# A change to a kernel

A Trainium2 kernel in Tile. Each change is traced through the code before it is run; then its result is given, and at the end why.

## The inputs

From the reference program:

~~~python
D_MODEL = 1024
BATCH = 1
SEQ = 512
DEPTH = 2
GRID_W = 64
CTX_LEN = 256
N_MIXERS = 2
BLK = 128
WINDOW = 128
ROPE_BASE = 10000.0
EPS = 1e-6
NEG_INF = -1e30
A_HEADS = 16
A_KV_HEADS = 4
A_GROUP = A_HEADS // A_KV_HEADS
A_HEAD_DIM = 64
A_WIDTH = A_HEADS * A_HEAD_DIM
A_KV_WIDTH = A_KV_HEADS * A_HEAD_DIM
A_IN = A_WIDTH + 2 * A_KV_WIDTH + A_WIDTH
B_HEADS = 16
B_NOPE = 64
B_ROPE = 32
B_V = 64
B_Q_RANK = 256
B_KV_RANK = 128
B_WIDTH = B_HEADS * B_V
B_IN = B_Q_RANK + B_KV_RANK + B_ROPE + B_WIDTH
DEPTH_2 = 1
NA_W = D_MODEL // 2
NA_HEAD_DIM = 64
NA_HEADS = NA_W // NA_HEAD_DIM
NA_KH = 8
NA_KW = 16
ML_W = D_MODEL // 2
ML_HEADS = 4
ML_HEAD_DIM = ML_W // ML_HEADS
MIX_W = NA_W + ML_W
ML_CHUNK = 64
CONV_W = 5
IN_SPLITS = (NA_W,) * 4 + (ML_W,) * 5 + (ML_HEADS,) * 4
IN_W = 4 * NA_W + 5 * ML_W + 4 * ML_HEADS
_drawn_inputs = setup_inputs
def setup_inputs(seed=0):
    out = dict(first_inputs(seed))
    for name, value in second_inputs(seed + 1).items():
        if name != "x":
            out[name + "_2"] = value
    return out
def setup_inputs(seed=0):
    import zlib
    import numpy as np
    out = dict(_drawn_inputs(seed))
    spreads = {}
    factors = {'norm_g_0': 8.0,
     'ada_b_0': 3.476,
     'a_sinks_0': 8.0,
     'norm_g_1': 8.0,
     'ada_b_1': 4.908,
     'b_q_norm_1': 8.0,
     'b_kv_norm_1': 8.0,
     'final_g': 2.801,
     'b_ada_2': 4.155,
     'norm_w_2': 2.695,
     'conv_b_2': 58.921,
     'rpb_2': 8.0,
     'ml_norm_w_2': 3.666}
    for name, (base, spread) in spreads.items():
        noise = np.random.default_rng([zlib.crc32(name.encode()), seed]).standard_normal(out[name].shape)
        drawn = base * np.exp(spread * noise) if base else spread * noise
        out[name] = __import__('jax').numpy.asarray(drawn.astype(out[name].dtype))
    for name, factor in factors.items():
        out[name] = (out[name] * factor).astype(out[name].dtype)
    return out
~~~

## The kernel

This version passes the check below. Parts that the changes do not touch are left out, as marked.

~~~python
from collections import deque
from contextlib import ExitStack
from itertools import chain, islice
import numpy as np
import concourse.bass as bass
import concourse.tile as tile
from concourse import mybir
from concourse._compat import with_exitstack
F32 = mybir.dt.float32
F32R = mybir.dt.float32r
I32 = mybir.dt.int32
AF = mybir.ActivationFunctionType
ALU = mybir.AluOpType
AX = mybir.AxisListType
PSUM = bass.MemoryType.PSUM
DRAM = bass.MemoryType.DRAM
P = 128
D = 1024
T = 512
C = 256
TC = T + C
KT = D // P
EPS = 1e-6
NEG = -1e30
MAGIC = float(0x5F3759DF)
URGENT = 300
NWL = 4
YB = (6, 5, 6, 4)
ADA0 = (1, 1, 1, 0, 1, 1, 1, 6)
WOP = 600
ADA1 = (0, 2, 2, 2, 1, 2, 2, 1)
U1 = (0, 0, 0, 1, 1, 1, 1, 0)
BH = ((4, 0), (0, 1), (2.6, 10.4))
AH = ((2, 2, 0, 0, 0, 0), (0, 0, 0, 2, 1, 1))
V_G0, V_B0, V_G1, V_B1, V_G2, V_B2, V_C, V_CC, V_C2 = 0, 8, 32, 40, 64, 72, 96, 104, 112
NV1 = 120
U_BIN, U_CB, U_CW, U_ML, U_QN, U_KN = 0, 36, 44, 84, 88, 90
NV2 = 91
def fv(ap):
    return ap.bitcast(F32)
@with_exitstack
def hybrid_dit_kernel(ctx: ExitStack, tc: tile.TileContext, A: dict, out: bass.AP):
    nc = tc.nc
    V, S, G, PE = nc.vector, nc.scalar, nc.gpsimd, nc.tensor
    cp = ctx.enter_context(tc.tile_pool(name="cp", bufs=1))
    sb = ctx.enter_context(tc.tile_pool(name="sb", bufs=2))
    ps = ctx.enter_context(tc.tile_pool(name="ps", bufs=2, space=PSUM))
    dr = ctx.enter_context(tc.tile_pool(name="dr", bufs=1, space=DRAM))
    yb = [YB[0]]
    spaces, home = {}, {}
    def open_space(name, tags, side="left"):
        st = ExitStack()
        pool = st.enter_context(tc.tile_pool(name=name, bufs=2, side=side, reuse_waits="tile"))
        spaces[name] = (st, [tag for tag, n, bufs in tags])
        for tag, n, bufs in tags:
            assert tag not in home, tag
            home[tag] = pool
            pool.tile([P, n], F32, tag=tag, name=f"{name}_{tag}", bufs=bufs)
    def close_space(*names):
        for name in names:
            st, tags = spaces.pop(name)
            st.close()
            for tag in tags:
                del home[tag]
    n_ = [0]
    def t_(shape, dt, tag, bufs=None, pool=sb):
        n_[0] += 1
        return pool.tile(list(shape), dt, tag=tag, name=f"{tag}_{n_[0]}", bufs=bufs)
    def w_(shape, dt, tag, bufs=None):
        return t_(shape, dt, tag, bufs, home[tag])
    scores = {}
    def open_scores(single):
        if scores:
            scores.pop("st").close()
        scores["st"] = st = ExitStack()
        scores["pool"] = st.enter_context(tc.tile_pool(name=f"ps{single}", bufs=2, space=PSUM))
    def spt():
        return t_([P, 1024], F32, "s", 2, scores["pool"])
    def sp1():
        return t_([P, 512], F32, "s1", 4, scores["pool"])
    def tpt(shape=(P, 512)):
        return t_(shape, F32, "t", 2, ps)
    def opt(shape=(P, 512)):
        return t_(shape, F32, "o", 1, ps)
    wide = [2, 0]
    def acc(shape=(P, 512)):
        wide[1] += 1
        ring = ("a", "ao", "asos", "at")[wide[0]]
        turn = ring[wide[1] % len(ring)]
        if turn == "t":
            return tpt(shape)
        if turn == "s":
            return spt()[:, 0:shape[1]]
        return opt(shape) if turn == "o" else t_(shape, F32, "acc", 1, ps)
    def dram(shape, name):
        return dr.tile(list(shape), F32, tag=name, name=name)
    open_scores(0)
    ident = t_([P, P], F32, "ident", 1, cp)
    nc.sync.dma_start(out=ident, in_=A["ident"])
    v1 = t_([P, NV1], F32, "v1", 1, cp)
    v2 = t_([P, NV2], F32, "v2", 1, cp)
    open_space("start", (("vst", P, 2), ("sc", 24, 1), ("x", D, 6), ("adar", D, 8), ("xT", KT * TC, 1), ("y", 512, YB[0])))
    for src, dst, n in (("vec1", v1, NV1), ("vec2", v2, NV2)):
        st = w_([n, P], F32, "vst", 2)
        nc.scalar.dma_start(out=st, in_=A[src])
        pt = tpt((P, P))
        PE.transpose(out=pt[:, 0:n], in_=st, identity=ident[0:n, 0:n])
        V.tensor_copy(out=dst, in_=pt[:, 0:n])
    sel = t_([P, 2 + 2 * P], F32, "sel", 1, cp)
    nc.scalar.dma_start(out=sel, in_=A["sel"])
    sinkb = t_([P, 16], F32, "sinkb", 1, cp)
    nc.scalar.dma_start(out=sinkb, in_=A["sinks"].partition_broadcast(P))
    nsink = t_([P, 16], F32, "nsink", 1, cp)
    sc = w_([P, 24], F32, "sc", 1)
    S.activation(out=sc, in_=v1[:, V_C:V_C + 24], func=AF.Tanh, scale=0.5)
    V.scalar_tensor_tensor(out=sc, in0=sc, scalar=1.0, in1=v1[:, V_C:V_C + 24], op0=ALU.add, op1=ALU.mult)
    cst = t_([P, KT, 16, 2], F32, "cst", 1, cp)
    cst2 = t_([P, KT, 32], F32, "cst2", 1, cp)
    for r in range(2):
        V.tensor_scalar(out=cst[:, :, :, r],
                        in0=sc[:, 8 * r:8 * r + 8].unsqueeze(2).to_broadcast([P, KT, 16]),
                        scalar1=0.5, scalar2=None, op0=ALU.mult)
    V.tensor_scalar(out=cst2, in0=sc[:, 16:24].unsqueeze(2).to_broadcast([P, KT, 32]),
                    scalar1=0.5, scalar2=None, op0=ALU.mult)
# ... lines 125 to 136 left out
        V.tensor_scalar(out=nv, in0=v, scalar1=-0.5, scalar2=None, op0=ALU.mult)
        j = t_([P, n], I32, f"nw_j{n}", 2)
        V.tensor_scalar(out=j, in0=v.bitcast(I32), scalar1=-0.5, scalar2=MAGIC, op0=ALU.mult, op1=ALU.add)
# ... lines 140 to 142 left out
        for _ in range(3):
# ... lines 144 to 151 left out
    def meansq(x, v):
        sq = t_([P, 2], F32, "sq", 6)
        for h in range(2):
            y = w_([P, 512], F32, "y", yb[0])
            S.activation(out=y, in_=x[:, h * 512:h * 512 + 512], func=AF.Square, scale=float(D ** -0.5),
                         accum_out=sq[:, h:h + 1])
        V.tensor_scalar(out=v, in0=sq[:, 0:1], scalar1=sq[:, 1:2], scalar2=EPS, op0=ALU.add, op1=ALU.add)
    def soon(n=URGENT):
        return tc.high_priority(offset=n)
    def copy(e, out, in_):
        if e is S:
            S.copy(out=out, in_=in_)
        else:
            e.tensor_copy(out=out, in_=in_)
    def split_into(hi, lo, src, he=V, le=G):
        copy(he, hi, src)
        le.tensor_tensor(out=lo, in0=src, in1=fv(hi), op=ALU.subtract)
    def raw_w(ap):
        n = ap.shape[1]
        r = []
        for h in range(2):
            t = t_([P, 4, n], F32, "wr", 3)
            nc.sync.dma_start(out=t, in_=ap[512 * h:512 * h + 512].rearrange("(k p) f -> p k f", p=P))
            r.append(t)
        return r
    w_hi, w_lo = [S], [V]
    def raw_c(ap):
        t = t_([P, KT, P], F32, "wr", 3)
        nc.sync.dma_start(out=t, in_=ap.rearrange("(k p) f -> p k f", p=P))
        return t
    def wsplit(src, shape):
        hi = t_(shape, F32R, "wh", 4)
        lo = t_(shape, F32R, "wl", NWL)
        split_into(hi, lo, src, w_hi[0], w_lo[0])
        return hi, lo
    def split_T(raw, late=False):
        hs = {}
        def at(k):
            i = k // 4
            if i not in hs:
                hs[i] = wsplit(raw[:, 4 * i:4 * i + 4, :], [P, 4, P])
            return hs[i][0][:, k % 4, :], hs[i][1][:, k % 4, :]
        if not late:
            at(0), at(4)
        return at
    def split_N(raw, places=None):
        n = raw[0].shape[2]
        qs = []
        for q in range(4):
            src = raw[q // 2][:, 2 * (q % 2):2 * (q % 2) + 2, :]
            if places is None:
                qs.append(wsplit(src, [P, 2, n]))
            else:
                hi, lo = [places[2 * i + q // 2][:, 2 * (q % 2):2 * (q % 2) + 2, :] for i in range(2)]
                split_into(hi, lo, src, w_hi[0], G)
                qs.append((hi, lo))
        return lambda k: (qs[k // 2][0][:, k % 2, :], qs[k // 2][1][:, k % 2, :])
    def follow(a, b):
        tc.add_manual_dep(a.ins, b.ins.name, mybir.DependencyInfo(
            mybir.DependencyClass.NoSync, mybir.DependencyReason.DATA), reason="order")
    behind, gate_mm = deque(), [None]
    def mm3(o, pairs, first=True, last=True):
        n = len(pairs)
        for i, ((ah, al), (bh, bl)) in enumerate(pairs):
            m = PE.matmul(out=o, lhsT=ah, rhs=bh, start=(first and i == 0), stop=False)
            if behind:
                follow(m, behind.popleft())
            PE.matmul(out=o, lhsT=ah, rhs=bl, start=False, stop=False)
            m = PE.matmul(out=o, lhsT=al, rhs=bh, start=False, stop=(last and i == n - 1))
        return m
    class HT:
        def __init__(self, with_ctx):
            self.lat = t_([P, 2, KT, T], F32R, "hT", 1)
            self.ctx = t_([P, 2, KT, C], F32R, "hTc", 1) if with_ctx else None
        def block(self, part, k0, n, b):
            if b < 4:
                return self.lat[:, part, k0:k0 + n, b * P:(b + 1) * P]
            return self.ctx[:, part, k0:k0 + n, (b - 4) * P:(b - 3) * P]
        def toks(self, k, t0, n):
            if t0 < T:
                return tuple(self.lat[:, i, k, t0:t0 + n] for i in range(2))
            return tuple(self.ctx[:, i, k, t0 - T:t0 - T + n] for i in range(2))
    class Fill:
        def __init__(self):
            self.jobs, self.cur, self.nxt = deque(), None, None
        def add(self, key, cost, job):
            self.jobs.append((key, cost, job))
        def _take(self):
            if not self.jobs:
                return None
            key, cost, job = self.jobs.popleft()
            next(job)
            return [key, cost, job]
# ... lines 245 to 257 left out
        def left(self, key):
            total, upto = 0.0, 0.0
            for j in [j for j in (self.cur, self.nxt) if j] + list(self.jobs):
                total += max(j[1], 0.0)
                if key is None or j[0] == key:
                    upto = total
            return upto
        def until(self, key):
            while any(key is None or j[0] == key for j in [j for j in (self.cur, self.nxt) if j] + list(self.jobs)):
                if self.step() is None:
                    break
    def weave(main, total, fill, key):
        rate = fill.left(key) / total
        owed = 0.0
        for c in main:
            owed += c * rate
            while owed > 0:
                f = fill.step()
                if f is None:
                    break
                owed -= f
        fill.until(key)
    def weave_even(main, total, fill, key):
        owed = 0.0
        for c in main:
            owed += fill.left(key) * min(c / max(total, c), 1.0)
            total -= c
            while owed > 0:
                f = fill.step()
                if f is None:
                    break
                owed -= f
        fill.until(key)
    class Ada:
        def __init__(self, l, w_ap, b_ap, stat, bcol, gcol):
            self.w, self.b, self.stat, self.bcol, self.gcol = w_ap, b_ap, stat, bcol, gcol
            self.mod = t_([P, 16, 2], F32, f"mod{l}", 1, cp)
            self.gs = t_([P, 8, 2], F32, f"gs{l}", 1, cp)
        def rows(self, raw):
            n = raw[0].shape[2]
            o = acc((P, n))
            for r in range(2):
                for j in range(4):
                    PE.matmul(out=o[32 * j:32 * j + 32, :], lhsT=self.stat[:, 4 * r + j], rhs=raw[r][:, j, :],
                              start=(r == 0), stop=(r == 1), tile_position=(0, 32 * j))
            R = t_([P, 512], F32, "adaR", 1)
            with soon():
                S.copy(out=R[:, 0:n], in_=o)
            return R
        def cols(self, raw, c0):
            n = raw[0].shape[2] // P
            R = self.rows(raw)
# ... lines 310 to 322 left out
        def cols2(self, raws, p):
# ... lines 324 to 329 left out
            R = t_([P, 512], F32, "adaR", 1)
# ... lines 331 to 345 left out
        def job_cols(self, n):
            raw = raw_w(self.w[:, n * 256:(n + 1) * 256])
            yield 0
            self.cols(raw, n * 256)
            yield 1.5
        def open_gates(self, n_gates):
            self.gates = [t_([P, D], F32, "gate", 2) for _ in range(n_gates)]
            for gt in self.gates:
                V.tensor_copy(out=gt[0:1, 0:1], in_=self.gs[0:1, 7, 0:1])
                nc.scalar.dma_start(out=gt, in_=self.b[2048:3072].partition_broadcast(P))
        def job_gates(self, n):
            raw = raw_w(self.w[:, 2048 + n * 256:2304 + n * 256])
            yield 0
            R = self.rows(raw)
            for r, gt in enumerate(self.gates):
                pg = acc((P, 256))
                PE.matmul(out=pg, lhsT=sel[:, 2 + r * P:2 + (r + 1) * P], rhs=R[:, 0:256], start=True, stop=True)
                g = gt[:, n * 256:n * 256 + 256]
                V.tensor_tensor(out=g, in0=g, in1=pg, op=ALU.add)
            yield 1.5
# ... lines 366 to 383 left out
    def proj_T(w, ht, t0, n, st=None):
        if st is not None:
            return st[:, t0:t0 + n]
        o = acc((P, n))
        gate_mm[0] = mm3(o, [(w(k), ht.toks(k, t0, n)) for k in range(KT)])
        return o
    def proj_N(w, ht, b, n):
        o = acc((P, n))
        mm3(o, [(ht.toks(k, b * P, P), w(k)) for k in range(KT)])
        return o
    def do_rope(x, tab, mask, r0, r1):
        sh = w_([P, T], F32, "sh", 1)
        V.stream_shuffle(out=sh[r0:r1], in_=x, mask=mask)
        G.tensor_tensor(out=sh[r0:r1], in0=sh[r0:r1], in1=tab[r0:r1, 1], op=ALU.mult)
        V.tensor_tensor(out=x, in0=x, in1=tab[r0:r1, 0], op=ALU.mult)
        V.tensor_tensor(out=x, in0=x, in1=sh[r0:r1], op=ALU.add)
    M16 = [i ^ 16 for i in range(32)]
    M8 = [i ^ 8 for i in range(32)]
    SEGS = [(0, T), (T, C)]
# ... lines 403 to 405 left out
        sg = w_([P, sum(n for _, n in segs)], F32, "sg", bufs)
# ... lines 407 to 419 left out
    def x4(i, shape, dt):
        return t_(shape, dt, f"x4{i}", 1)
    def job_wo(store, w_ap, k0):
        if k0 == 2:
            store.clear()
            store["w"] = [None] * 4
        raw = []
        for k in range(k0, k0 + 2):
            raw.append(t_([P, D], F32, "wr", 3))
            nc.sync.dma_start(out=raw[-1], in_=w_ap[k * P:(k + 1) * P, :])
        for i, r in enumerate(raw):
            if k0 == 0:
                store["w"][i] = [wsplit(r[:, h * 512:h * 512 + 512], [P, 512]) for h in range(2)]
            else:
                hi, lo = x4(2 * i, [P, D], F32R), x4(2 * i + 1, [P, D], F32R)
                store["w"][k0 + i] = [(hi[:, h * 512:h * 512 + 512], lo[:, h * 512:h * 512 + 512]) for h in range(2)]
                for h in range(2):
                    split_into(*store["w"][k0 + i][h], r[:, h * 512:h * 512 + 512], S, V if i else G)
        yield 0
    def load_rest(store, w_ap):
        store["raw"] = []
        with soon(WOP):
            for k in range(4, KT):
                for h in range(2):
                    store["raw"].append(w_([P, 512], F32, "wol", 9))
                    nc.sync.dma_start(out=store["raw"][-1], in_=w_ap[k * P:(k + 1) * P, h * 512:h * 512 + 512])
    def split_rest(store, ks):
        with soon(WOP):
            for k in ks:
                store["w"].append([])
                for h in range(2):
                    hi, lo = w_([P, 512], F32R, f"woh{k}", 2), w_([P, 512], F32R, "wol", 9)
                    split_into(hi, lo, store["raw"].pop(0), V if k == 4 else S, G if k == 7 else V)
                    store["w"][k].append((hi, lo))
    def out_proj(w_ap, store, O, nb, gate_of, x_src, done, post, early, between=lambda b: None, final=False,
# ... lines 455 to 458 left out
        w = store["w"]
        def mm(b, c0, o, ks):
            n = o.shape[1]
            for k in ks:
                h, at = divmod(c0, 512)
                mm3(o, [(O.toks(k, b * P, P), [x[:, at:at + n] for x in w[k][h]])], k == 0, k == KT - 1)
# ... lines 465 to 479 left out
        def banks(b):
            if final and b == 2:
                return [(0, opt()), (512, t_([P, 512], F32, "acc", 1, ps))]
            if final and b == 3:
                return [(0, spt()[:, 0:512]), (512, opt()[:, 0:256]), (768, t_([P, 512], F32, "acc", 1, ps)[:, 0:256])]
            o = spt()
            return [(0, o[:, 0:512]), (512, o[:, 512:1024])]
# ... lines 487 to 518 left out
    def put_o(o_dram, O, c, t0, src):
        n = src.shape[1]
        if O is not None:
            split_into(*O.toks(c, t0, n), src, S, G)
        else:
            nc.sync.dma_start(out=o_dram[c * P:(c + 1) * P, t0:t0 + n], in_=src)
    def get_o(o_dram, O, c, stage):
        n = o_dram.shape[1]
        r = stage(n)
        nc.sync.dma_start(out=r, in_=o_dram[c * P:(c + 1) * P, :])
        for t, t0, n in ((O.lat, 0, T), (O.ctx, T, C)):
            if t is not None:
                split_into(t[:, 0, c, :], t[:, 1, c, :], r[:, t0:t0 + n], S, G if c % 2 else V)
    WO = (*((f"woh{k}", 512, 2) for k in range(4, KT)), ("wol", 512, 9))
    x1_d = dram((T, D), "x1_d")
    x2_d = dram((T, D), "x2_d")
    fill = Fill()
    w0 = A["a_w_in_0"]
    KK, VV = {}, []
    un0 = [{} for _ in range(8)]
    def parts_T(w, store):
        st = store["st"] = spt()
        for k in range(0, KT, 2):
            for t0, n in SEGS:
                mm3(st[:, t0:t0 + n], [(w(k + i), ht.toks(k + i, t0, n)) for i in range(2)], k == 0, k + 2 == KT)
            if k == 2:
                w(4)
            if k + 2 < KT:
                yield 0
# ... lines 548 to 584 left out
    X = []
# ... lines 586 to 619 left out
    wide[0] = 1
# ... lines 621 to 644 left out
    O = None
    def open_o(o_dram, stage, n=7):
        nonlocal O
        O = HT(o_dram.shape[1] > T)
        for c in range(n):
            get_o(o_dram, O, c, stage)
    def job_v0():
        wv = split_N(raw_w(w0[:, 1280:1536]))
        yield 0
        for b in range(6):
            o = proj_N(wv, ht, b, 256).rearrange("p (h d) -> p h d", h=4)
            vv = w_([P, 4, 64], F32, "v", 6)
            with soon():
                S.copy(out=vv, in_=o)
            VV.append(vv)
            yield 2.6
    NORM0 = [dict(V=V,G=G,S=S)[x_] for x_ in 'VG']
    CP0 = [dict(V=V,G=G,S=S)[x_] for x_ in 'SV']
    def attend0(c):
        kv = c // 2
        q, kk = un0[c]["q"], KK[kv]
        for bp in range(3):
            op = opt((P, 256))
            pp, keys = [], []
            for bi in range(2):
# ... lines 670 to 684 left out
                for e in range(2):
# ... lines 686 to 692 left out
                    V.tensor_tensor_reduce(out=pt[:, 0:nk], in0=s_[:, c0:c0 + nk], in1=mask0[:, m0:m0 + nk],
                                           scale=-1.0, scalar=nsink[:, h:h + 1], op0=ALU.add, op1=ALU.min,
                                           accum_out=nm[:, e:e + 1])
                    S.activation(out=pt[:, 0:nk], in_=pt[:, 0:nk], func=AF.Exp, scale=-1.0,
# ... lines 697 to 707 left out
            for i, kb in enumerate(order):
# ... lines 709 to 716 left out
                ph = w_([P, 512], F32, "pth", 4)
                copy(CP0[i % len(CP0)], ph[:, 0:2 * n], tt[:, 0:2 * n])
                vt = VV[kb][:, kv]
                for e in range(2):
# ... lines 721 to 732 left out
    def gate0(c):
        while pending and pending[0][0] <= c:
            c_, bp, og = pending.popleft()
            G.tensor_tensor(out=og, in0=og, in1=un0[c_]["sg"][:, bp * 256:bp * 256 + 256], op=ALU.mult)
            put_o(o0_d, O, c_, bp * 256, og)
            if c < 7:
                break
    def normalise(p_, r, n, e):
        if e is G:
            G.tensor_tensor(out=p_, in0=p_, in1=r.to_broadcast([P, n]), op=ALU.mult)
        elif e is S:
            S.mul(out=p_, in_=p_, mul=r)
        else:
            V.tensor_scalar(out=p_, in0=p_, scalar1=r, scalar2=None, op0=ALU.mult)
    def resume(job):
        yield 0
        yield from job
    fill.add("k0", 3.9, resume(first[0]))
    fill.add("q", 3.9, resume(first[1]))
    fill.until("q")
    w_hi[0], w_lo[0] = V, G
    wide[0] = 2
    fill.add("v", 15.6, job_v0())
    wo = {}
    def add_u0(c):
        fill.add(("u", c), 7.8, job_gate_T(un0[c], w0[:, 1536 + P * c:1664 + P * c], ht, SEGS, bufs=3))
    ada_jobs = deque([("a", 1.5, ada1.job_cols(n)) for n in range(8)] + [("g", 1.5, ada0.job_gates(n)) for n in range(4)])
    for c in range(8):
        if c < 7:
# ... lines 762 to 771 left out
        for _ in range(ADA0[c]):
            fill.add(*ada_jobs.popleft())
        fill.add(("end", c), 0, iter([0]))
    fill.until("v")
    wide[0] = 0
    for c in range(8):
        if c == 7:
            open_o(o0_d, lambda n: w_([P, n], F32, "qf", 2), 6)
        weave(attend0(c), 15.6, fill, ("end", c))
    wide[0] = 1
    close_space("at0")
    open_space("lr", (("cq0", 2 * T, 1), ("cq1", 2 * T, 1), ("ckv0", TC, 1), ("ckv1", TC, 1), ("krf", TC, 1)))
# ... lines 784 to 790 left out
    def wide_w(w_ap, n):
        raw, hl = [], []
        for k in range(KT):
            raw.append(w_([P, n], F32, "wal", 9))
            nc.sync.dma_start(out=raw[k], in_=w_ap[k * P:(k + 1) * P, :])
        for k in range(KT):
            hl.append((w_([P, n], F32R, "wah", 8), w_([P, n], F32R, "wal", 9)))
            split_into(*hl[k], raw[k], S, G)
        return lambda k, a=0: (hl[k][0][:, a:], hl[k][1][:, a:])
    wa = []
    def x_src0(b):
        return A["x"][b * P:(b + 1) * P] if b < 4 else A["ctx"][(b - 4) * P:(b - 3) * P]
    def done0(b, xt, v):
        if b < 4:
            nc.scalar.dma_start(out=x1_d[b * P:(b + 1) * P, :], in_=xt)
        norm_T(xt, rsqrt(v[:, 0:1], 1), O, b, ada1, 0 if b < 4 else 1)
    def scale_split(hi, lo, src, col):
        S.mul(out=hi, in_=src, mul=col)
        V.scalar_tensor_tensor(out=lo, in0=src, scalar=col, in1=fv(hi), op0=ALU.mult, op1=ALU.subtract)
    def ranks(b, amid=None):
        a0 = 0 if b < 4 else 256
        n = 416 - a0
        kv = 256 - a0
        o = acc((P, n))
        own = mm3(o, [(O.toks(k, b * P, P), wa[0](k, a0)) for k in range(KT)])
        sq = t_([P, 2], F32, "sqr", 4)
        xn = w_([P, 416], F32, "xn", 1)
        if b < 4:
            S.activation(out=xn[:, 0:256], in_=o[:, 0:256], func=AF.Square, scale=1 / 16.0, accum_out=sq[:, 1:2])
        S.activation(out=xn[:, kv:kv + P], in_=o[:, kv:kv + P], func=AF.Square, scale=float(P ** -0.5),
                     accum_out=sq[:, 0:1])
        m = 2 if b < 4 else 1
        V.tensor_scalar(out=sq[:, 0:m], in0=sq[:, 0:m], scalar1=EPS, scalar2=None, op0=ALU.add)
# ... lines 824 to 826 left out
        V.tensor_scalar(out=xn[:, kv:kv + P], in0=o[:, kv:kv + P], scalar1=rs[:, 0:1], scalar2=None, op0=ALU.mult)
        S.copy(out=xn[:, kv + P:n], in_=o[:, kv + P:n])
        if amid:
            behind.append(own)
            amid()
        pt = tpt()
        for k in range(kv // P + 1):
            tr = PE.transpose(out=pt[:, k * P:(k + 1) * P], in_=xn[:, k * P:(k + 1) * P], identity=ident)
            if amid:
                follow(tr, gate_mm[0])
        PE.transpose(out=pt[0:32, 384:512], in_=xn[:, kv + P:n], identity=ident)
        ts = slice(b * P, (b + 1) * P)
        for k in range(kv // P):
            scale_split(cqT[0][:, k, ts], cqT[1][:, k, ts], pt[:, k * P:(k + 1) * P], qng[:, k:k + 1])
        scale_split(ckvT[0][:, ts], ckvT[1][:, ts], pt[:, kv:kv + P], v2[:, U_KN:U_KN + 1])
        S.copy(out=krf[64:96, ts], in_=pt[0:32, 384:512])
    def last_ranks(b):
        with tc.high_priority(offset=URGENT if b == 5 else 0):
            ranks(b, (lambda: next(ahead[4])) if b == 5 else None)
    grp = {}
    un1 = [{} for _ in range(8)]
    def job_group1(g):
        rq = t_([P, 2, 384], F32, "wr", 3)
        nc.sync.dma_start(out=rq, in_=A["b_w_uq_1"][:, 384 * g:384 * g + 384].rearrange("(k p) f -> p k f", p=P))
        rk = t_([P, 512], F32, "wr", 3)
        nc.sync.dma_start(out=rk, in_=A["b_w_ukv_1"][:, 512 * g:512 * g + 512])
        yield 0
        rq4 = rq.rearrange("p k (h x) -> p k h x", x=96)
        wq = x4(0, [P, 2, 2, 256], F32R)
        wq = [wq[:, i] for i in range(2)]
        split_into(wq[0].rearrange("p k (h x) -> p k h x", x=64), wq[1].rearrange("p k (h x) -> p k h x", x=64),
                   rq4[:, :, :, 0:64])
        wr_ = [t_([P, 2, P], F32R, t, n) for t, n in (("wh", 4), ("wl", NWL))]
        split_into(wr_[0].rearrange("p k (h x) -> p k h x", x=32), wr_[1].rearrange("p k (h x) -> p k h x", x=32),
                   rq4[:, :, :, 64:96])
        wk = [w_([P, 2, 4, 64], F32R, t, 1) for t in ("wkh", "wkl")]
        split_into(wk[0], wk[1], rk.rearrange("p (h t x) -> p t h x", t=2, x=64))
        wkf = [x.rearrange("p t h x -> p t (h x)") for x in wk]
        o = acc()
        mm3(o, [((wr_[0][:, k], wr_[1][:, k]), (cqT[0][:, k], cqT[1][:, k])) for k in range(2)])
        qrf = x4(3, [P, T], F32)
        with soon():
            S.copy(out=qrf, in_=o)
        do_rope(qrf, rope1, M8, 0, P)
        qr = x4(1, [P, 2, T], F32R)
        split_into(qr[:, 0], qr[:, 1], qrf)
        yield 1.3
        vv = w_([P, 6, 256], F32, "v", 2)
        grp[g] = (wq, wkf, qr, vv)
        for b0 in range(0, 6, 2):
            o = acc()
            for b in range(b0, b0 + 2):
                mm3(o[:, (b - b0) * 256:(b - b0 + 1) * 256],
                    [((ckvT[0][:, b * P:(b + 1) * P], ckvT[1][:, b * P:(b + 1) * P]), (wkf[0][:, 1], wkf[1][:, 1]))])
            with soon():
                S.copy(out=vv[:, b0:b0 + 2, :], in_=o.rearrange("p (b f) -> p b f", b=2))
            yield 0.65
    def job_pair1(c):
        yield 0
        g, p2 = divmod(c, 2)
        wq, wkf, qr, vg = grp[g]
        cs = slice(p2 * P, (p2 + 1) * P)
        ks, qs = [], []
        for e in range(2):
            ks.append(KT1[(2 * c + e) % 4])
            q = Q1[0:97, :, (2 * c + e) % 4]
            hq = 2 * p2 + e
            nc.sync.dma_start(out=fv(q[64:96]), in_=fv(qr[32 * hq:32 * hq + 32]))
            qs.append(q)
        o = acc()
        mm3(o, [((wq[0][:, k, cs], wq[1][:, k, cs]), (cqT[0][:, k], cqT[1][:, k])) for k in range(2)])
        with soon():
            for e in range(2):
                S.copy(out=qs[e][0:64, 0, :], in_=o[64 * e:64 * e + 64])
            for e in range(2):
                V.tensor_tensor(out=qs[e][0:64, 1, :], in0=o[64 * e:64 * e + 64], in1=fv(qs[e][0:64, 0, :]),
                                op=ALU.subtract)
        yield 1.3
        for t0, n in SEGS:
            o = acc((P, n))
            mm3(o, [((wkf[0][:, 0, cs], wkf[1][:, 0, cs]), (ckvT[0][:, t0:t0 + n], ckvT[1][:, t0:t0 + n]))])
            kt = [[ks[e][0:64, i, t0:t0 + n] for i in range(2)] for e in range(2)]
            with soon():
                for e in range(2):
                    S.copy(out=kt[e][0], in_=o[64 * e:64 * e + 64])
                for e in range(2):
                    V.tensor_tensor(out=kt[e][1], in0=o[64 * e:64 * e + 64], in1=fv(kt[e][0]), op=ALU.subtract)
            yield 1.0
        un1[c].update(q=qs, k=ks, v=vg[:, :, cs])
    def maxima1(c, marks=None):
        nl = t_([P, 3, 8], F32, "nm8", 2)
        for e in range(2):
            q, k = [u[0:96, 0] for u in (un1[c]["q"][e], un1[c]["k"][e])]
            for b in range(4):
                at = 4 * e + b
                s_ = sp1()
                m = PE.matmul(out=s_, lhsT=q[:, b * P:(b + 1) * P], rhs=k[:, 0:T], start=True, stop=True)
                if marks is not None:
                    marks.append(m)
                V.tensor_reduce(out=nl[:, 0, at:at + 1], in_=s_, axis=AX.X, op=ALU.max, negate=True)
                yield 0.25
                if b % 2:
                    s_ = sp1()
                    for i in range(2):
                        m = PE.matmul(out=s_[:, i * C:(i + 1) * C], lhsT=q[:, (b - 1 + i) * P:(b + i) * P],
                                      rhs=k[:, T:TC], start=True, stop=True)
                    if marks is not None:
                        marks.append(m)
                    V.tensor_reduce(out=nl[:, 1, at - 1:at + 1], in_=s_.rearrange("p (b k) -> p b k", b=2), axis=AX.X,
                                    op=ALU.max, negate=True)
                    yield 0.25
        V.tensor_tensor(out=nl[:, 2], in0=nl[:, 0], in1=nl[:, 1], op=ALU.min)
        yield 0.0
        nt = tpt((P, P))
        PE.transpose(out=nt[0:8, :], in_=nl[:, 2], identity=ident)
        nr = w_([8, 2, P], F32R, "nr", 1)
        split_into(nr[:, 0], nr[:, 1], nt[0:8, :], S, V)
        rows = Q1.rearrange("p i s (b t) -> p i (s b) t", t=P)[96:97, :, 8 * (c % 2):8 * (c % 2) + 8]
        for i in range(2):
            nc.scalar.dma_start(out=fv(rows[:, i]), in_=fv(nr[:, i]))
        yield 0.1
    rope1 = None
    ahead = [job_gate_T(un1[c], w1[:, 416 + P * c:544 + P * c], O, SEGS[:1], bufs=4) for c in range(4)]
    ahead[1:1] = [job_group1(0), job_pair1(0)]
    def between0(b):
        nonlocal rope1
        if b == 4:
            w_hi[0] = S
            open_space("pair1", (("sh", T, 1), ("zb", T, 1), ("sg", T, 4), ("wkh", 512, 1), ("wkl", 512, 1),
                                 ("v", 1536, 2), ("og", T, 1)), "right")
            rope1 = x4(2, [P, 2, T], F32)
            nc.scalar.dma_start(out=rope1, in_=A["ropeB"])
            for j, n in zip(ahead, AH[0]):
                for _ in range(n):
                    next(j)
            do_rope(krf[64:96, 0:T], rope1, M8, 64, 96)
        if b == 5:
            for j, n in zip(ahead, AH[1]):
                for _ in range(n):
                    next(j)
    out_proj(A["a_w_o_0"], wo, O, 6, lambda b: ada0.gates[0 if b < 4 else 1], x_src0, done0, last_ranks,
             lambda: wa.append(wide_w(w1[:, 0:416], 416)), between0)
    ht = O
    close_space("wo0")
    open_space("at1", (("p", 2 * T, 4), ("ac", 2 * T, 1), ("nr", 2 * P, 1), ("kt", 2 * TC, 4)))
    ada1.open_gates(1)
    KT1 = [w_([97, 2, TC], F32R, "kt", 4) for _ in range(4)]
    for i in range(2):
        G.memset(fv(KT1[0][96:97, i, :]), 1.0 - i)
    for t0, n in SEGS:
        ts = slice(t0, t0 + n)
        split_into(KT1[0][64:96, 0, ts], KT1[0][64:96, 1, ts], krf[64:96, ts], S, G)
        for i in (1, 2, 3):
            nc.sync.dma_start(out=fv(KT1[i][64:97, :, ts]), in_=fv(KT1[0][64:97, :, ts]))
    Q1 = t_([P, 2, 4, T], F32R, "hTc", 1)
    def attend1(c):
        u = un1[c]
        vv = u["v"]
        og = w_([P, T], F32, "og", 1)
# ... lines 986 to 989 left out
        def values(kb):
            for e in range(2):
                with tc.high_priority(offset=URGENT * e):
                    m = PE.matmul(out=op[64 * e:64 * e + 64, :], lhsT=vv[:, kb, 64 * e:64 * e + 64],
                                  rhs=pts[kb][:, e * T:(e + 1) * T], start=(kb == 0), stop=(kb == 5),
                                  tile_position=(0, 64 * e))
                if e == 0:
                    tc.add_manual_dep(m.ins, exps[kb].ins.name, mybir.DependencyInfo(
                        mybir.DependencyClass.Sync, mybir.DependencyReason.DATA), reason="both heads")
        for kb in range(6):
            pt = w_([P, 2 * T], F32, "p", 4)
            for e in range(2):
                Q, K = u["q"][e], u["k"][e]
# ... lines 1003 to 1010 left out
            yield 1.4
            if kb == 1 and c < 7:
                fill.until(("pair", c + 1))
                ahead = maxima1(c + 1)
            if kb:
                values(kb - 1)
                yield 0.85
            yield from islice(ahead, 4 if kb == 4 else 3)
        yield from ahead
        values(5)
        yield 0.85
        S.mul(out=og, in_=op, mul=0.5)
        dn = tpt()
        for e in range(2):
            PE.matmul(out=dn[64 * e:64 * e + 64, :], lhsT=ones64, rhs=sm[:, e * T:(e + 1) * T], start=True, stop=True,
                      tile_position=(0, 64 * e))
        for q0 in (0, C):
            V.reciprocal(out=dn[:, q0:q0 + C], in_=dn[:, q0:q0 + C])
        V.tensor_tensor(out=og, in0=og, in1=dn, op=ALU.mult)
        if c == 7 and U1[7]:
            fill.until(("u", 7))
            open_o(o1_d, lambda n: t_([P, n], F32, "wr", 3))
        G.tensor_tensor(out=og, in0=og, in1=u["sg"], op=ALU.mult)
        put_o(o1_d, O, c, 0, og)
    def add_u1(c):
        fill.add(("u", c), 5.2, job_gate_T(un1[c], w1[:, 416 + P * c:544 + P * c], ht, SEGS[:1], bufs=4))
    ada_jobs = deque([("a", 1.5, ada2.job_cols(n)) for n in range(8)] + [("g", 1.5, ada1.job_gates(n)) for n in range(4)])
    us = iter(range(4, 8))
    for i, key in ((0, "u"), (3, "u"), (4, "u"), (1, "grp"), (2, "pair")):
        fill.add(key, 2.0, resume(ahead[i]))
    for c in range(8):
        if c < 7:
            fill.add(("pair", c + 1), 3.3, job_pair1(c + 1))
        for _ in range(U1[c]):
            add_u1(next(us))
        if c == 6 + U1[7]:
            fill.add("wo", 0, job_wo(wo, A["b_w_o_1"], 2))
            fill.add("wo", 0, job_wo(wo, A["b_w_o_1"], 0))
        for _ in range(ADA1[c]):
            fill.add(*ada_jobs.popleft())
        if c % 2 == 0 and c < 6:
            fill.add(("grp", c // 2 + 1), 3.3, job_group1(c // 2 + 1))
        fill.add(("end", c), 0, iter([0]))
    wide[0] = 2
    fill.until("pair")
    wide[0] = 3
    open_scores(1)
    marks = []
    for _ in maxima1(0, marks):
        pass
    behind.extend(marks[1:9])
    for _ in ahead[5]:
        pass
    w_hi[0] = S
    O = None
    for c in range(8):
        if c == 7 and not U1[7]:
            open_o(o1_d, lambda n: t_([P, n], F32, "wr", 3))
        weave_even(attend1(c), 17.3 if c < 7 else 14.4, fill, ("end", c))
    w_hi[0] = V
    wide[0] = 1
    open_scores(2)
    yb[0] = YB[2]
    close_space("at1", "pair1", "lr")
    open_space("wo", WO[::-1])
    open_space("wo1", (("wal", 512, 9), ("wah", 512, 8), ("hf", 512, 2), ("y", 512, YB[2]), ("fg", D, 1), ("bv", 512, 1)), "right")
    w2 = A["w_in_2"]
    bcol = lambda c: v2[:, U_BIN + c:U_BIN + c + 1]
    vnat_d = dram((T, 512), "vnat_d")
    fg = w_([P, D], F32, "fg", 1)
    nc.scalar.dma_start(out=fg, in_=A["final_g"].partition_broadcast(P))
    bv = w_([P, 512], F32, "bv", 1)
    nc.scalar.dma_start(out=bv, in_=A["b_in"][1024:1536].partition_broadcast(P))
    wv = []
    def done1(b, xt, v):
        sq = t_([P, 2], F32, "sq", 6)
        for h in range(2):
            cs = slice(h * 512, h * 512 + 512)
            V.tensor_tensor(out=xt[:, cs], in0=xt[:, cs], in1=fg[:, cs], op=ALU.mult)
            y = w_([P, 512], F32, "y", yb[0])
            S.activation(out=y, in_=xt[:, cs], func=AF.Square, scale=float(D ** -0.5), accum_out=sq[:, h:h + 1])
        vz = t_([P, 1], F32, "vz", 2)
        V.tensor_scalar(out=vz, in0=sq[:, 0:1], scalar1=sq[:, 1:2], scalar2=EPS, op0=ALU.add, op1=ALU.add)
        V.tensor_scalar(out=vz, in0=vz, scalar1=EPS, scalar2=None, op0=ALU.subtract)
        V.scalar_tensor_tensor(out=v[:, 1:2], in0=v[:, 0:1], scalar=EPS, in1=vz, op0=ALU.mult, op1=ALU.add)
# ... lines 1096 to 1101 left out
    def na_values(b):
        o = acc()
        mm3(o, [(O.toks(k, b * P, P), wv[0](k)) for k in range(KT)])
        vf = w_([P, 512], F32, "y", yb[0])
        V.tensor_tensor(out=vf, in0=o, in1=bv, op=ALU.add)
        nc.sync.dma_start(out=vnat_d[b * P:(b + 1) * P, :], in_=vf)
    SO, MV, bmoz = [], [], []
    def job_mv(half, apart=False):
# ... lines 1110 to 1115 left out
        for b in range(4):
            o = proj_N(w, ht, b, 256)
            with soon():
                V.tensor_tensor(out=MV[b][:, 2 * half:2 * half + 2, 0:P], in0=o.rearrange("p (h d) -> p h d", h=2),
                                in1=bmoz[0][:, 256 * half:256 * half + 256].rearrange("p (h d) -> p h d", h=2), op=ALU.add)
            yield 2.6
    def job_o(half):
        w = split_N(raw_w(w2[:, 3584 + 256 * half:3840 + 256 * half]))
        yield 0
        for b in range(4):
            o = proj_N(w, ht, b, 256)
            d = SO[b][:, 256 * half:256 * half + 256]
            zf = w_([P, 256], F32, "zf", 2)
            with soon():
                V.tensor_tensor(out=zf, in0=o, in1=bmoz[1][:, 256 * half:256 * half + 256], op=ALU.add)
            S.activation(out=d, in_=zf, func=AF.Tanh, scale=0.5)
            V.tensor_scalar(out=d, in0=d, scalar1=0.5, scalar2=0.5, op0=ALU.mult, op1=ALU.add)
            yield 2.6
# ... lines 1134 to 1164 left out
    def job_rows():
# ... lines 1166 to 1168 left out
        for i in range(2):
# ... lines 1170 to 1172 left out
            for q, s0 in ((0, 0), (1, 8), (2, 4), (3, 12)):
                G.tensor_copy(out=wz[:, :, 32 * q:32 * q + 4], in_=rg_[:, 4 * i:4 * i + 4, s0:s0 + 4])
            split_into(hl[0], hl[1], wz)
            wgh.append(hl)
        gb = t_([P, 1], F32, "gb", 1, cp)
# ... lines 1178 to 1181 left out
        S.activation(out=pre, in_=o, func=AF.Identity, bias=gb)
        fg_ = w_([64, T], F32, "pth", 2)
        S.copy(out=fg_, in_=pre[64:128])
        la = w_([64, T], F32, "ptl", 2)
        V.scalar_tensor_tensor(out=la, in0=fg_, scalar=-1.0, in1=fg_, op0=ALU.mult, op1=ALU.max)
        S.activation(out=la, in_=la, func=AF.Exp, scale=-1.0)
        S.activation(out=la, in_=la, func=AF.Ln, bias=1.0)
        V.scalar_tensor_tensor(out=fg_, in0=fg_, scalar=0.0, in1=la, op0=ALU.min, op1=ALU.subtract)
        ones = w_([64, T], F32, "qf", 2)
        G.memset(ones, 1.0)
# ... lines 1192 to 1195 left out
        V.tensor_tensor(out=gt_, in0=pre[0:64], in1=Bt, op=ALU.subtract)
# ... lines 1197 to 1199 left out
        V.tensor_tensor(out=Bt, in0=Bt, in1=Mt, op=ALU.add)
        S.activation(out=Bt, in_=Bt, func=AF.Exp, scale=-1.0)
        V.tensor_scalar(out=Mt, in0=Mt, scalar1=-1.0, scalar2=None, op0=ALU.mult)
# ... lines 1203 to 1213 left out
    WIN = [(0, 24), (8, 32), (24, 32), (40, 24)]
    un2 = [{} for _ in range(4)]
    VW = t_([P, 2, 8, P], F32, "hTc", 1)
    def job_nq(c):
# ... lines 1218 to 1220 left out
        qf = w_([P, T], F32, "qf", 2)
        with soon():
            S.activation(out=qf.rearrange("p (j r c) -> p r j c", j=4, r=8),
                         in_=o.rearrange("p (r j c) -> p r j c", r=8, j=4), func=AF.Identity, scale=0.125,
                         bias=qb8[:, c:c + 1])
        q = w_([P, 2, T], F32R, "q", 2)
        for e in range(2):
            a, z = 64 * e, 64 - 64 * e
            split_into(q[a:a + 64, e, :], q[z:z + 64, e, :], qf[a:a + 64], S, V)
        un2[c]["q"] = q
        yield 5.2
    def job_nk(c):
# ... lines 1233 to 1235 left out
        kf = w_([P, T], F32, "qf", 2)
        with soon():
            S.activation(out=kf, in_=o, func=AF.Identity, bias=bcol(4 + c))
        kks = []
        for e in range(2):
            kk = w_([P, 2, T], F32R, "kk", 3)
            a, z = 64 * e, 64 - 64 * e
            split_into(kk[a:a + 64, 0, :], kk[a:a + 64, 1, :], kf[a:a + 64])
            nc.sync.dma_start(out=fv(kk[z:z + 64]), in_=fv(kk[a:a + 64]))
            kks.append(kk)
        yield 5.2
        un2[c]["k"] = kks
    def attend2(c):
# ... lines 1249 to 1266 left out
        for jp in range(2):
            op = opt((P, 256))
            for ji in range(2):
# ... lines 1270 to 1277 left out
                for e in range(2):
# ... lines 1279 to 1283 left out
                    V.tensor_tensor_reduce(out=pt[:, e, 0:nk], in0=so, in1=bmj[:, e].rearrange("p r w -> p (r w)"),
                                           scale=-1.0, scalar=3e38, op0=ALU.add, op1=ALU.min,
                                           accum_out=nm[:, e:e + 1])
                    S.activation(out=pt[:, e, 0:nk], in_=pt[:, e, 0:nk], func=AF.Exp, scale=-1.0,
# ... lines 1288 to 1309 left out
        G.tensor_tensor(out=og, in0=og, in1=un2[c]["sg"], op=ALU.mult)
        put_o(o2_d, O, c, 0, og)
    MQ = [[None] * 4 for _ in range(2)]
# ... lines 1313 to 1325 left out
        S.activation(out=cv, in_=up[:, 0:T], func=AF.Identity, scale=cw(0), bias=v2[:, U_CB + f:U_CB + f + 1])
# ... lines 1327 to 1329 left out
        S.activation(out=th, in_=cv, func=AF.Tanh, scale=0.5)
        V.scalar_tensor_tensor(out=cv, in0=th, scalar=1.0, in1=cv, op0=ALU.add, op1=ALU.mult)
# ... lines 1332 to 1334 left out
        S.mul(out=hi, in_=cv, mul=sc_)
        V.scalar_tensor_tensor(out=lo, in0=cv, scalar=sc_, in1=fv(hi), op0=ALU.mult, op1=ALU.subtract)
        MQ[i][h] = (hi, lo)
        yield 5.2
    def add_conv(h):
        for i in range(2):
            fill.add(("conv", h), 5.2, job_conv(i, h))
    def add_qk(c):
        fill.add(("q", c), 5.2, job_nq(c))
        fill.add(("k", c), 5.2, job_nk(c))
# ... lines 1345 to 1348 left out
    def rows_first():
        next(rows)
        yield 0
        yield next(rows)
# ... lines 1353 to 1361 left out
    wide[0] = 2
    fill.until("rows")
    wide[0] = 0
    O = None
# ... lines 1366 to 1371 left out
    wide[0] = 1
    un3 = [{} for _ in range(4)]
    PM2 = [None] * 4
    def scores2(h):
# ... lines 1376 to 1382 left out
        PM = []
# ... lines 1384 to 1400 left out
    def head2(h):
        fill.until(("mv", h // 2))
        fill.until(("o", h // 2))
        PM = PM2[h]
# ... lines 1405 to 1432 left out
        V.tensor_scalar(out=v4, in0=ba[:, :, 1], scalar1=EPS, scalar2=None, op0=ALU.add)
# ... lines 1434 to 1442 left out
        V.scalar_tensor_tensor(out=om, in0=tt, scalar=mlw[:, h:h + 1], in1=un3[h]["sg"], op0=ALU.mult, op1=ALU.mult)
        put_o(o2_d, O, 4 + h, 0, om)
    def amid(main, n, h):
        for i, c in enumerate(main):
            if i == n:
                finish2(h)
            yield c
    def add_z(h):
        fill.add(("z", h), 5.2, job_gate_T(un3[h], w2[:, 4096 + P * h:4224 + P * h], ht, SEGS[:1],
                                          bcol(32 + h)))
# ... lines 1453 to 1476 left out
    wide[0] = 1
# ... lines 1478 to 1482 left out
    def done2(b, xt, v):
        for h in range(2):
            cs = slice(h * 512, h * 512 + 512)
            G.tensor_tensor(out=xt[:, cs], in0=xt[:, cs], in1=fg[:, cs], op=ALU.mult)
        r = rsqrt(v[:, 0:1], 1)
        for h in range(2):
            cs = slice(h * 512, h * 512 + 512)
            if h:
                V.tensor_scalar(out=xt[:, cs], in0=xt[:, cs], scalar1=r, scalar2=None, op0=ALU.mult)
            else:
                S.mul(out=xt[:, cs], in_=xt[:, cs], mul=r)
            (nc.sync if h else nc.scalar).dma_start(out=out[b * P:(b + 1) * P, cs], in_=xt[:, cs])
# ... lines 1495 to 1498 left out
def _tables():
    def axial(rot):
# ... lines 1501 to 1511 left out
        return np.stack([np.tile(cos, (reps, 1)), np.tile(sn * sgn[:, None], (reps, 1))], axis=1)
# ... lines 1513 to 1554 left out
def kernel(**inputs):
# ... lines 1556 to 1559 left out
    for name, a in _layout(inputs).items():
        arrays[f"in_{name}_dram"] = a
        aps[name] = nc.dram_tensor(f"in_{name}_dram", a.shape, mybir.dt.from_np(a.dtype), kind="ExternalInput").ap()
    out = nc.dram_tensor("out_0_dram", (1, T, D), F32, kind="ExternalOutput").ap()
# ... lines 1564 to 1568 left out
~~~

## The check

Each version is built for the chip and then run in the instruction-level simulator with its race detector on. The run must end, and the outputs must be finite and agree with the reference within bounds. A version can fail by a data race, a semaphore race, a deadlock, NaN or inf, wrong values, a read of memory that it has not written, or a refusal by the build. The simulator fills memory that was never written with NaN and refuses most reads of bytes that still belong to an earlier tile. Tile gives a tile its slot at its first write; tiles of one tag take their slots in the order in which the code first writes them, while other ready work may be reordered; a deadlock over slots is found when the kernel is built.

## Change 1, to the kernel above

~~~diff
--- before.py
+++ after.py
@@ -28,7 +28,7 @@
 YB = (6, 5, 6, 4)
 ADA0 = (1, 1, 1, 0, 1, 1, 1, 6)
 WOP = 600
-ADA1 = (0, 2, 2, 2, 1, 2, 2, 1)
+ADA1 = (2, 1, 2, 2, 1, 2, 1, 1)
 U1 = (0, 0, 0, 1, 1, 1, 1, 0)
 BH = ((4, 0), (0, 1), (2.6, 10.4))
 AH = ((2, 2, 0, 0, 0, 0), (0, 0, 0, 2, 1, 1))
@@ -85,7 +85,7 @@
     wide = [2, 0]
     def acc(shape=(P, 512)):
         wide[1] += 1
-        ring = ("a", "ao", "asos", "at")[wide[0]]
+        ring = ("a", "ao", "asos", "at", "aot")[wide[0]]
         turn = ring[wide[1] % len(ring)]
         if turn == "t":
             return tpt(shape)
@@ -897,7 +897,9 @@
         mm3(o, [((wq[0][:, k, cs], wq[1][:, k, cs]), (cqT[0][:, k], cqT[1][:, k])) for k in range(2)])
         with soon():
             for e in range(2):
-                S.copy(out=qs[e][0:64, 0, :], in_=o[64 * e:64 * e + 64])
+                q_ = S.copy(out=qs[e][0:64, 0, :], in_=o[64 * e:64 * e + 64])
+                if c == 1:
+                    follow(q_, un1[0]["last"])
             for e in range(2):
                 V.tensor_tensor(out=qs[e][0:64, 1, :], in0=o[64 * e:64 * e + 64], in1=fv(qs[e][0:64, 0, :]),
                                 op=ALU.subtract)
@@ -908,11 +910,11 @@
             kt = [[ks[e][0:64, i, t0:t0 + n] for i in range(2)] for e in range(2)]
             with soon():
                 for e in range(2):
-                    S.copy(out=kt[e][0], in_=o[64 * e:64 * e + 64])
+                    last = S.copy(out=kt[e][0], in_=o[64 * e:64 * e + 64])
                 for e in range(2):
                     V.tensor_tensor(out=kt[e][1], in0=o[64 * e:64 * e + 64], in1=fv(kt[e][0]), op=ALU.subtract)
             yield 1.0
-        un1[c].update(q=qs, k=ks, v=vg[:, :, cs])
+        un1[c].update(q=qs, k=ks, v=vg[:, :, cs], last=last)
     def maxima1(c, marks=None):
         nl = t_([P, 3, 8], F32, "nm8", 2)
         for e in range(2):
@@ -935,12 +937,14 @@
                     V.tensor_reduce(out=nl[:, 1, at - 1:at + 1], in_=s_.rearrange("p (b k) -> p b k", b=2), axis=AX.X,
                                     op=ALU.max, negate=True)
                     yield 0.25
-        V.tensor_tensor(out=nl[:, 2], in0=nl[:, 0], in1=nl[:, 1], op=ALU.min)
+        with soon():
+            V.tensor_tensor(out=nl[:, 2], in0=nl[:, 0], in1=nl[:, 1], op=ALU.min)
         yield 0.0
         nt = tpt((P, P))
         PE.transpose(out=nt[0:8, :], in_=nl[:, 2], identity=ident)
         nr = w_([8, 2, P], F32R, "nr", 1)
-        split_into(nr[:, 0], nr[:, 1], nt[0:8, :], S, V)
+        with soon():
+            split_into(nr[:, 0], nr[:, 1], nt[0:8, :], S, V)
         rows = Q1.rearrange("p i s (b t) -> p i (s b) t", t=P)[96:97, :, 8 * (c % 2):8 * (c % 2) + 8]
         for i in range(2):
             nc.scalar.dma_start(out=fv(rows[:, i]), in_=fv(nr[:, i]))
@@ -1038,6 +1042,8 @@
     us = iter(range(4, 8))
     for i, key in ((0, "u"), (3, "u"), (4, "u"), (1, "grp"), (2, "pair")):
         fill.add(key, 2.0, resume(ahead[i]))
+    for _ in range(ADA1[0]):
+        fill.add(*ada_jobs.popleft())
     for c in range(8):
         if c < 7:
             fill.add(("pair", c + 1), 3.3, job_pair1(c + 1))
@@ -1046,21 +1052,27 @@
         if c == 6 + U1[7]:
             fill.add("wo", 0, job_wo(wo, A["b_w_o_1"], 2))
             fill.add("wo", 0, job_wo(wo, A["b_w_o_1"], 0))
-        for _ in range(ADA1[c]):
+        for _ in range(ADA1[c] if c else 0):
             fill.add(*ada_jobs.popleft())
         if c % 2 == 0 and c < 6:
             fill.add(("grp", c // 2 + 1), 3.3, job_group1(c // 2 + 1))
         fill.add(("end", c), 0, iter([0]))
     wide[0] = 2
+    fill.until("grp")
+    wide[0] = 4
+    open_scores(1)
     fill.until("pair")
-    wide[0] = 3
-    open_scores(1)
     marks = []
-    for _ in maxima1(0, marks):
+    first1 = maxima1(0, marks)
+    for _ in islice(first1, 13):
         pass
     behind.extend(marks[1:9])
     for _ in ahead[5]:
         pass
+    fill.until("a")
+    for _ in first1:
+        pass
+    wide[0] = 3
     w_hi[0] = S
     O = None
     for c in range(8):
~~~

### Trace

1. The diff, in order.
 - `ADA1` changes from (0,2,2,2,1,2,2,1) to (2,1,2,2,1,2,1,1): the distribution of the 12 `ada_jobs`.
 - `acc` gains ring 4, `"aot"`: PSUM tags `acc` (1 buffer), `o` (1), `t` (2).
 - `job_pair1` names the q copy `q_` and, for c == 1, calls `follow(q_, un1[0]["last"])`; the k copy becomes `last`, stored in `un1[c]`.
 - `maxima1` puts the `nl` minimum and the `nr` split under `soon()`.
 - `ADA1[0]` jobs are added before the c loop, and the loop skips c = 0.
 - `fill.until("grp")`, ring 4 and `open_scores(1)` come before `fill.until("pair")`; `maxima1(0)` is driven 13 yields, then `ahead[5]`, then `fill.until("a")`, then the rest of it, then ring 3.

2. Count of `ADA1`. Old: 0+2+2+2+1+2+2+1 = 12. New: 2+1+2+2+1+2+1+1 = 12. `ada_jobs` holds 8 entries keyed `"a"` and 4 keyed `"g"`, so no `popleft` meets an empty deque. The "a" jobs fall as 2 up front, 1 at c=1, 2 at c=2, 2 at c=3, 1 at c=4. The "g" jobs fall as 2 at c=5, 1 at c=6 and 1 at c=7. Counts close.

3. Ring 4. `ring[wide[1] % 3]` gives a, o or t; turn "t" returns `tpt`, "o" returns `opt`, else the `acc` tag. None needs the scores pool, so closing the `s` pool before `fill.until("pair")` leaves no `spt()` call behind, while `sp1` is served by the new pool. All shapes passed are at most 512 fp32, one bank. No fault here.

4. `follow(q_, un1[0]["last"])`. Is the key present when c == 1 runs? `un1[c].update(..., last=last)` stands after the last yield of pair 0. Pair 0 is added as `"pair"` and drained by `fill.until("pair")`, whose loop goes on while that key is still in `cur`, `nxt` or `jobs`. Job 1, if taken early by `_take`, stops at its first line `yield 0`. Both instructions are ScalarE, `a` being later in the code than `b`, so the NoSync edge points backwards in program order and adds no cycle.

5. `maxima1(0)` driven by `islice(first1, 13)`. Per e: b=0 yields 1, b=1 yields 2, b=2 yields 1, b=3 yields 2, making 6; two heads make 12. The `yield 0.0` after the minimum is the 13th. So the generator pauses before `nt = tpt((P, P))`. `marks` then has 12 entries and `marks[1:9]` 8. That agrees with the intended use. The `soon()` blocks alter priority only; the operands are unchanged.

6. `fill.until("a")`. Which jobs does it drain? The body is `while any(key is None or j[0] == key for j in ... + list(self.jobs))`. All queue entries are added before this point, the c loop included. Every column job carries the same plain key, from `("a", 1.5, ada2.job_cols(n)) for n in range(8)`. The loop therefore continues until the eighth "a" is gone, not the second. `step` is left out, but `_take` takes from the left of one deque.

7. The queue after `"pair"`, by hand:
 - front: a, a.
 - c=0: pair 1, grp 1, end 0.
 - c=1: pair 2, a, end 1.
 - c=2: pair 3, a, a, grp 2, end 2.
 - c=3: pair 4, u 4, a, a, end 3.
 - c=4: pair 5, u 5, a (the eighth), grp 3, end 4.
 So pairs 1 to 5, groups 1 and 2, and gates 4 and 5 (pair 5 and u 5 lie before the last "a") are all traced before `attend1(0)` starts. Previously `("pair", c + 1)` was forced only inside `attend1(c)`, and `weave_even` stopped at `("end", c)`.

8. What that does to Q1 and KT1. Slots are `(2 * c + e) % 4`: pair 0 holds 0,1; pair 1 holds 2,3; pair 2 holds 0,1; pair 4 holds 0,1 again. `un1[0]["k"]` is the same KT1[0] and KT1[1]. `attend1(0)` reads `u["q"][e], u["k"][e]`, which in program order were last written by pair 4. Were it to run, heads 0 and 1 would score with pair 4's queries and keys against maxima from pair 0: wrong numbers, or an exponential overflow. The question is whether it gets that far.

9. Slots of tag `v`. `open_space("pair1", ... ("v", 1536, 2) ...)` gives two. Group 0 takes one, group 1 the other. Group 2's `vv = w_([P, 6, 256], F32, "v", 2)` is first written by `S.copy(out=vv[:, b0:b0 + 2, :], ...)` and needs group 0's slot. That slot is free only after every accessor of group 0's tile, and `un1[0]["v"]` is one such view: `values(kb)` in `attend1(0)` uses `lhsT=vv[:, kb, ...]`. So group 2's copies wait for matmuls of `attend1(0)` (and of `attend1(1)`).

10. Does `attend1(0)` in turn wait on something behind those copies? Group 2's three `o = acc()` calls in the b0 loop are consecutive turns of ring 4, hence one each of `acc`, `o` and `t`. Each bank is released only by its `S.copy` into `vv`, which waits. `acc` and `o` have one buffer each. Pair 4, next in the code, calls `acc` three times, one turn on each tag; the calls on `acc` and `o` come behind the held tiles in first-write order. So pair 4's writes of Q1 and KT1 slots 0,1 cannot all happen. `attend1(0)` reads those bytes after them and therefore waits on pair 4. Its `op` is in left-out lines and is not needed for this argument.

11. The cycle: group 2's copy to `vv` waits for release of group 0's `v`; that waits for `values` of `attend1(0)`; their `pts` come from scores of `u["q"]`, `u["k"]`, which wait for pair 4's writes to slots 0,1; those wait for PSUM tiles held by group 2's copies. The score lines themselves are left out, but `Q, K = u["q"][e], u["k"][e]` shows what feeds them. Reordering does not break it, since each edge is a data or slot dependency.

12. A second cycle of the same kind? `("sg", T, 4)` has four slots, taken by gates 0 to 3 from `ahead`. Gate 4's `sg` needs gate 0's, whose last reader is `in1=u["sg"]` at the end of `attend1(0)`. Gate 4 precedes `attend1(0)` in the code, and pair 5 and the later "a" jobs follow it. The body of `job_gate_T` is partly left out, so its PSUM tile is not argued; it only strengthens the slot trouble.

13. Weighing. The ring, the `follow` edge, the 13-yield split and the `ADA1` total all hold. `fill.until("a")` drains far more than two jobs and runs groups and pairs ahead of their consumers. Overwritten Q1/KT1 would give wrong or infinite values, but the slot cycle over `v` and the PSUM tags is met while scheduling, before any value exists. Forecast: a deadlock over slots, found at the build.

Verdict before the run: it deadlocks (chance of passing: 5 in 100).

### Result

The version deadlocked.

~~~text
DeadlockException: Deadlock detected!
Tile v_1304_6078 (needed by I-6086, InstTensorCopy from kernel.py::882) is waiting for a slot of tag 'v' of pool 'pair1' (bufs=2); all of that tag's slots are held by v_1221_5676, v_1268_5905.
Tile acc_1314_6126 (needed by I-6127, InstMatmult from kernel.py::216) is waiting for a slot of tag 'acc' of pool 'ps' (bufs=1); all of that tag's slots are held by acc_1306_6087.
Tile o_1315_6134 (needed by I-6135, InstMatmult from kernel.py::216) is waiting for a slot of tag 'o' of pool 'ps' (bufs=1); all of that tag's slots are held by o_1307_6095.
Tile sg_1318_6146 (needed by I-6174, InstActivation from kernel.py::416) is waiting for a slot of tag 'sg' of pool 'pair1' (bufs=4); all of that tag's slots are held by sg_1163_5393, sg_1191_5519, sg_1211_5612, sg_1248_5799.
Tile t_1335_6235 (needed by I-6236, InstMatmult from kernel.py::216) is waiting for a slot of tag 't' of pool 'ps' (bufs=2); all of that tag's slots are held by t_1305_6079, t_1326_6196.
Tile wr_1338_6253 (needed by I-6254, InstDMACopy from kernel.py::174) is waiting for a slot of tag 'wr' of pool 'sb' (bufs=3); all of that tag's slots are held by wr_1316_6142, wr_1317_6144, wr_1337_6251.
If the tiles on a line above must be live at the same time, raise bufs= for their tag or give some of them another tag.
  line 1576, in kernel: with tile.TileContext(nc, schedule_with_timeline_sim=True) as tc:
~~~

## Trying a fix

Step 6 found the fault; steps 9, 10 and 12 foresaw its effect. `v_1304_6078` meets two held `v` slots, `acc_1314_6126` and `o_1315_6134` queue behind it, and `sg_1318_6146` meets four held ones. The two front jobs need a key of their own.

~~~diff
--- before.py
+++ after.py
@@ -1044,5 +1044,5 @@
         fill.add(key, 2.0, resume(ahead[i]))
     for _ in range(ADA1[0]):
-        fill.add(*ada_jobs.popleft())
+        fill.add("a_first", *ada_jobs.popleft()[1:])
     for c in range(8):
         if c < 7:
@@ -1070,5 +1070,5 @@
     for _ in ahead[5]:
         pass
-    fill.until("a")
+    fill.until("a_first")
     for _ in first1:
         pass
~~~

The wait now ends after the two front column jobs, so group 2, pairs 2 to 5 and gates 4 and 5 are again finished only within the attention loop. `popleft()[1:]` keeps the cost and the job, and the total of 12 stays. A step may still start pair 1 and group 1 early. The remaining risk is the `wr` ring of three tiles around `ahead[5]` and these jobs, with `step` left out; no cycle shows there. Chance of passing: 85 in 100.

The patched version passed the check.

The run confirms that the build ends without a deadlock and that the check passes; the patched version was not run on a chip. It does not test the `wr` risk apart, and what a step takes early was a guess at left-out lines. The patch cures the fault and keeps the change's early start of two column jobs. Another place to mend is behind those jobs: a zero-cost entry with its own key, like `("end", c)`, to drain to.

## Why change 1 failed

The rule comes from the code and the message: a tag's slot returns only after every accessor of its tile, so a job drained ahead of the readers that free its slots waits for them. It deadlocks when those readers in turn wait for what that job, or a job that itself waits behind it for data or a slot, has yet to write or release.

Before the change, `fill.until("pair")` was the last drain ahead of the attention loop. Inside that loop `weave_even` stopped at `("end", c)`, so the readers of the older tiles were emitted before the jobs that reuse their slots.

On a chip. The build stops while the instructions are being ordered, so no program exists and nothing reaches a chip.

The trace in hindsight. Steps 6 to 11 decided it: the two `v` slots and the held banks are borne out by the message, the shared key by the repair that passed. The message lists waits, not the closing edge of the cycle. Step 12's `sg` wait is in the message too; whether it would deadlock alone is not shown, since the patched version also no longer drains gate 4 there. The overwritten `Q1` and `KT1` of step 8 were not run.

Step 10 says "Group 2's three `o = acc()` calls in the b0 loop are consecutive turns of ring 4". That would be false if `fill.step` interleaved two jobs there: the message shows the three tiles as `t_1305_6079`, `acc_1306_6087`, `o_1307_6095`, so the turns came out consecutive here.

Steps 6, 10, 11 and 12 rested partly on left-out lines: `step`, the score lines and `job_gate_T`.

To carry over. When a drain by key is added to a job queue, list every queued entry with that key and all that precedes the last one, then count each tag's slots against tiles whose readers are emitted only after the drain. Where the slots run out, see whether those readers wait for the drained jobs; a wait without such a loop is no deadlock.
